# A change to a kernel

A Trainium2 kernel in raw Bass. Each change is traced through the code before it is run; then its result is given, and at the end why.

## The inputs

From the reference program:

~~~python
D_MODEL = 1024
BATCH = 1
SEQ = 1024
DEPTH = 1
MEM_LEN = 256
HEAD_DIM = 64
SB_HEADS = 8
FOX_HEADS = 8
MEM_HEADS = 4
SB_WIDTH = SB_HEADS * HEAD_DIM
FOX_WIDTH = FOX_HEADS * HEAD_DIM
MEM_WIDTH = MEM_HEADS * HEAD_DIM
MIX_WIDTH = SB_WIDTH + FOX_WIDTH + MEM_WIDTH
TOTAL_HEADS = SB_HEADS + FOX_HEADS + MEM_HEADS
IN_WIDTH = 3 * SB_WIDTH + 3 * FOX_WIDTH + FOX_HEADS + MEM_WIDTH + MIX_WIDTH
Q_BLOCK = 128
EPS = 1e-6
kernel_name = "hybrid_stickbreak_fox_memxattn"
_drawn_inputs = setup_inputs
def setup_inputs(seed: int = 0) -> dict:
    key = jax.random.key(seed)
    ks = jax.random.split(key, 11)
    f32 = jnp.float32
    x = jax.random.normal(ks[0], (BATCH, SEQ, D_MODEL), f32)
    mem = jax.random.normal(ks[1], (BATCH, MEM_LEN, D_MODEL), f32)
    norm_w = 1.0 + 0.02 * jax.random.normal(ks[2], (DEPTH, D_MODEL), f32)
    w_in = jax.random.normal(ks[3], (DEPTH, D_MODEL, IN_WIDTH), f32) * D_MODEL ** -0.5
    b_forget = 0.1 * jax.random.normal(ks[4], (DEPTH, FOX_HEADS), f32)
    mem_norm_w = 1.0 + 0.02 * jax.random.normal(ks[5], (DEPTH, D_MODEL), f32)
    w_mem_kv = jax.random.normal(ks[6], (DEPTH, D_MODEL, 2 * MEM_WIDTH), f32) * D_MODEL ** -0.5
    out_norm_w = 1.0 + 0.02 * jax.random.normal(ks[7], (DEPTH, MIX_WIDTH), f32)
    w_out = jax.random.normal(ks[8], (DEPTH, MIX_WIDTH, D_MODEL), f32) * MIX_WIDTH ** -0.5
    final_norm_w = 1.0 + 0.02 * jax.random.normal(ks[9], (D_MODEL,), f32)
    return {"x": x, "mem": mem, "norm_w": norm_w, "w_in": w_in, "b_forget": b_forget,
            "mem_norm_w": mem_norm_w, "w_mem_kv": w_mem_kv, "out_norm_w": out_norm_w,
            "w_out": w_out, "final_norm_w": final_norm_w}
def setup_inputs(seed=0):
    import zlib
    import numpy as np
    out = dict(_drawn_inputs(seed))
    spreads = {}
    factors = {'norm_w': 3.402,
     'b_forget': 3.965,
     'mem_norm_w': 7.793,
     'out_norm_w': 5.732,
     'final_norm_w': 2.849}
    for name, (base, spread) in spreads.items():
        noise = np.random.default_rng([zlib.crc32(name.encode()), seed]).standard_normal(out[name].shape)
        drawn = base * np.exp(spread * noise) if base else spread * noise
        out[name] = __import__('jax').numpy.asarray(drawn.astype(out[name].dtype))
    for name, factor in factors.items():
        out[name] = (out[name] * factor).astype(out[name].dtype)
    return out
~~~

## The kernel

This version passes the check below. Parts that the changes do not touch are left out, as marked.

~~~python
from contextlib import ExitStack
import concourse.bass as bass
from concourse import mybir
ALU = mybir.AluOpType
ACT = mybir.ActivationFunctionType
AX_X = mybir.AxisListType.X
F32 = mybir.dt.float32
F32R = mybir.dt.float32r
I32 = mybir.dt.int32
P = 128
D = 1024
S = 1024
KT = D // P
NB = S // P
HD = 64
NPAIR = 4
MPAIR = 2
MEM = 256
MB = MEM // P
NT_OUT = 2 * NPAIR + MPAIR
FH = 8
CW = 512
EPS = 1e-6
SCALE = HD ** -0.5
LOWEST = -3.0e38
UNITS = 2 * NB
EXP_LAG = 1
T_LAG = 2
PV_LAG = {"sb": 3, "fx": 3, "last": 3, "mm": 4}
RING = 3
LIGHT = 2.0
HEAD = 2
FIRST_TILES = 3
TURN_TILES = 8
MEM_TILE0 = FIRST_TILES + TURN_TILES * (NPAIR - 1) + 5
N_TILES = MEM_TILE0 + 2 * MPAIR + 2 * MPAIR
FIRST_PIECES = 2 * FIRST_TILES + 2
TURN_PIECES = 24
RSQRT_STEPS = 4 + 3 * 3
TURN_STEPS = 2 * RSQRT_STEPS + 4 * 1 + 4 * 3 + 2 * 6
def tile_pieces(what, tile):
    return [(what, tile, 0, 8), (what, tile, 1, 8)]
QKV_PIECES = tile_pieces("K", 0) + tile_pieces("Q", 1) + tile_pieces("V", 2) + [("VT", None, 0, 1), ("VT", None, 1, 1)]
FIRST_ORDER = [("K", 0, 0, 8), ("Q", 1, 0, 8), ("K", 0, 1, 8), ("Q", 1, 1, 8)] + QKV_PIECES[4:]
SB_PIECES = QKV_PIECES + tile_pieces("G0", 3) + tile_pieces("G1", 4)
FX_PIECES = QKV_PIECES
LAST_PIECES = ([("memT", None, g, 1) for g in range(4)]
               + [("memK", 0, 0, 4), ("memK", 1, 1, 4), ("memV", 2, 0, 4), ("memV", 3, 1, 4)]
               + tile_pieces("memQ0", 4) + tile_pieces("memQ1", 5) + tile_pieces("memG0", 6))
PIECES = {"sb": SB_PIECES, "fx": FX_PIECES, "last": LAST_PIECES, "mm": tile_pieces("memG1", 7)}
TAIL = {"sb": 1, "fx": 3, "last": 1, "mm": 0}
N_UNITS = {"sb": UNITS, "fx": UNITS, "last": UNITS, "mm": 2 * UNITS}
STEPS = {k: n + PV_LAG[k] for k, n in N_UNITS.items()}
MEM_STEP = 4
ACTIVE = {"sb": (HEAD, STEPS["sb"]), "fx": (HEAD, STEPS["fx"]), "last": (MEM_STEP + 2, UNITS + 1), "mm": (HEAD, 24)}
WO_STEP = {2: 0, 4: 1, 6: 2, 9: 3, 25: 4, 26: 5, 28: 6, 30: 7, 32: 8, 34: 9}
Y_STEP = {24: 0, 27: 1}
def plan(kind):
    pieces, tail = PIECES[kind], TAIL[kind]
    n_steps = STEPS[kind]
    inside = pieces[:len(pieces) - tail]
    total = sum(p[3] for p in inside)
    ends, at = [], 0
    for p in inside:
        at += p[3]
        ends.append(at)
    first, behind = ACTIVE[kind]
    def weight(s):
        if not first <= s < behind:
            return 0
        return 1 if kind == "mm" else LIGHT - Causal.width(s) / S if s < UNITS else LIGHT
    weights = [weight(s) for s in range(n_steps)]
    issued = [round(total * sum(weights[:s + 1]) / sum(weights)) for s in range(n_steps)]
    parts = [issued[s] - (issued[s - 1] if s else 0) for s in range(n_steps)]
    done = [[q for q, e in enumerate(ends) if (issued[s - 1] if s else 0) < e <= issued[s]] for s in range(n_steps)]
    return parts, done, list(range(len(inside), len(pieces)))
def head_block(u, kind=None):
    if kind == "mm":
        return u // NB, u % NB
    v = u // 2
    return (0, v) if u % 2 == 0 else (1, NB - 2 - 2 * (v // 2) + v % 2)
def early_row(kind, step):
    row = step - (STEPS[kind] - HEAD)
    return row if row >= 0 else None
class Causal:
    @staticmethod
    def width(u):
        return (head_block(u)[1] + 1) * P
    @staticmethod
    def count(u):
        return -(-Causal.width(u) // CW)
    @staticmethod
    def before(u):
        return sum(Causal.count(v) for v in range(u))
class Memory:
    @staticmethod
    def width(u):
        return MEM
    @staticmethod
    def count(u):
        return 1
    @staticmethod
    def before(u):
        return u
def spans(width):
    return [(c, min(c + CW, width)) for c in range(0, width, CW)]
def hybrid_layer(nc, x, mem, w_tiles, w_forget, w_out, norm_w, mem_norm_w, out_norm_w, b_forget,
                 final_norm_w, out):
    yT_dram = nc.dram_tensor("yT_dram", (NT_OUT, P, S), F32, kind="Internal").ap()
    negL_dram = nc.dram_tensor("negL_dram", (FH, S), F32, kind="Internal").ap()
    with ExitStack() as ctx:
        def sb(name, shape, dt=F32):
            return ctx.enter_context(nc.sbuf_tensor(name, shape, dt))
        def sem(name):
            return ctx.enter_context(nc.semaphore(name))
        hT = sb("hT", [P, 2, KT, S], F32R)
        sb_heads = sb("sb_heads", [P, 8 * S], F32R)
        fx_heads = sb("fx_heads", [P, 8 * S], F32R)
        w_raw = sb("w_raw", [P, KT * P])
        w_parts = sb("w_parts", [P, 2, 2, KT * P], F32R)
        pT = sb("pT", [P, 3, 2, CW], F32R)
        work = sb("work", [P, 6, S])
        negL = sb("negL", [P, 2, S])
        y = sb("y", [P, NB, 2, HD])
        silu = sb("silu", [P, 2, S])
        diag = sb("diag", [P, 2, P])
        o_tmp = sb("o_tmp", [P, 4, HD])
        ident = sb("ident", [P, P])
        out_g = sb("out_g", [P, NT_OUT])
        in_g = sb("in_g", [P, KT])
        mem_g = sb("mem_g", [P, KT])
        b_f = sb("b_f", [FH, 1])
        peak = sb("peak", [P, 4 * RING])
        npeak = sb("npeak", [P, 2 * UNITS])
        rowsum = sb("rowsum", [P, 2 * UNITS])
        rinv = sb("rinv", [P, 4])
        ssq = sb("ssq", [P, MPAIR, NB, 2])
        rs = sb("rs", [P, 3, 2 * UNITS])
        banks = ctx.enter_context(nc.psum_tensor("banks", [P, 8, CW], F32))
        S_BANK, T_BANK, O_BANK, PJ_BANK = 0, 3, 5, 6
        def q_of(region):
            return region[:, 0:2 * S].rearrange("p (h t) -> p h t", h=2)
        def k_of(region):
            return region[:, 2 * S:6 * S].rearrange("p (h l t) -> p h l t", h=2, l=2)
        def v_of(region):
            return region[:, 6 * S:8 * S].rearrange("p (b h c) -> p b h c", b=NB, h=2)
        def v_raw(c):
            return silu[:, 0, c * CW:(c + 1) * CW]
        mem_k = sb_heads[:, 0:2 * S].rearrange("p (h l t) -> p h l t", h=4, l=2)
        mem_q = sb_heads[:, 2 * S:6 * S].rearrange("p (h t) -> p h t", h=4)
        memT = sb_heads[:, 2 * S:6 * S].rearrange("p (l k t) -> p l k t", l=2, k=KT)
        mem_v = sb_heads[:, 6 * S:7 * S].rearrange("p (b h c) -> p b h c", b=MB, h=4)
        forget_hi = fx_heads[:, 0:KT * FH]
        forget_lo = fx_heads[:, KT * FH:2 * KT * FH]
        mem_rows = [work[:, RING + b, :] for b in range(MB)]
        y2 = work[:, RING, :].rearrange("p (b h c) -> p b h c", b=NB, h=2)
        y_of = [y[:, :, :, :], y2]
        hT_flat = hT[:, :, :, :].rearrange("p l k t -> p (l k t)")
        wo_at = [(fx_heads, 2 * D * j) for j in range(4)] + [(hT_flat, 2 * D * j) for j in range(NT_OUT - 4)]
        wo_hl = [r[:, a:a + 2 * D].rearrange("p (l n) -> p l n", l=2) for r, a in wo_at]
        wo_raw = [w_raw[:, :], work[:, RING + 1, :], work[:, RING + 2, :]]
        y_raw = [negL[:, b, :] for b in range(2)]
        YW = 2 * NPAIR * P
        y_at = 2 * D * (NT_OUT - 4)
        y_hl = [hT_flat[:, y_at + 2 * YW * b:y_at + 2 * YW * (b + 1)].rearrange("p (l j t) -> p l j t", l=2, j=2 * NPAIR)
                for b in range(2)]
        mem_hl = sb_heads[:, 4 * S:8 * S].rearrange("p (l j t) -> p l j t", l=2, j=MPAIR)
        x_rows = [work[:, i, :] for i in range(6)] + [silu[:, i, :] for i in range(2)]
        y_flat = y[:, :, :, :].rearrange("p a b c -> p (a b c)")
        f_u, f_a, f_m, f_one = work[0:FH, 2, :], y_flat[0:FH, :], silu[0:FH, 1, :], work[0:FH, 5, :]
        res = [work[:, i, :] for i in range(RING)]
        final_g = y_flat
        squares = work[:, RING, :]
        consts_in, w_in_dma, wf_in = sem("consts_in"), sem("w_in_dma"), sem("wf_in")
        x_in = [sem(f"x_in{b}") for b in range(NB)]
        ident_zero, ident_done = sem("ident_zero"), sem("ident_done")
        x_ssq, x_scaled = sem("x_ssq"), sem("x_scaled")
        xT_ready, xT_hi, xT_lo = sem("xT_ready"), sem("xT_hi"), sem("xT_lo")
        wf_hi, wf_lo, f_logit = sem("wf_hi"), sem("wf_lo"), sem("f_logit")
        f_abs, f_exp, f_ln, f_scan, negL_out, negL_in = (sem("f_abs"), sem("f_exp"), sem("f_ln"), sem("f_scan"),
                                                         sem("negL_out"), sem("negL_in"))
        w_hi, w_lo = sem("w_hi"), sem("w_lo")
        piece_ready, piece_hi, piece_done, k_dup = sem("piece_ready"), sem("piece_hi"), sem("piece_done"), sem("k_dup")
        s_ready, sb_read, fx_read = sem("s_ready"), sem("sb_read"), sem("fx_read")
        fail_masked, beta_masked, scanned, sb_p = sem("fail_masked"), sem("beta_masked"), sem("scanned"), sem("sb_p")
        diag_ready, fx_max, fx_p = sem("diag_ready"), sem("fx_max"), sem("fx_p")
        t_ready, t_hi, t_lo, pv_done = sem("t_ready"), sem("t_hi"), sem("t_lo"), sem("pv_done")
        o_lo, o_read, o_done, y_ready, y_out = sem("o_lo"), sem("o_read"), sem("o_done"), sem("y_ready"), sem("y_out")
        gate_sig = sem("gate_sig")
        mem_in, mem_ssq, mem_rstd, mem_scaled, mem_evac = (sem("mem_in"), sem("mem_ssq"), sem("mem_rstd"),
                                                           sem("mem_scaled"), sem("mem_evac"))
        wo_in, wo_hi, wo_lo = [sem(f"wo_in{i}") for i in range(3)], sem("wo_hi"), sem("wo_lo")
        yb_in, xb_in, fin_in = [sem("yb_in0"), sem("yb_in1")], [sem(f"xb_in{i}") for i in range(RING)], sem("fin_in")
        my_hi, my_lo = sem("my_hi"), sem("my_lo")
        yb_hi, yb_lo, proj_out, res_sum, res_ssq, res_done = (sem("yb_hi"), sem("yb_lo"), sem("proj_out"), sem("res_sum"),
                                                              sem("res_ssq"), sem("res_done"))
        stored = [sem(f"stored{i}") for i in range(RING)]
        dve_step = sem("dve_step")
        def tile_no(kind, it, j):
            if kind == "sb":
                return it * TURN_TILES + (FIRST_TILES + j)
            if kind == "fx":
                return it * TURN_TILES + (FIRST_TILES + 5 + j)
            return MEM_TILE0 + j
        SB_N, LAST_N = 14, 16
        def piece_no(kind, it, q):
            if kind == "sb":
                return it * TURN_PIECES + (FIRST_PIECES + q)
            if kind in ("fx", "last"):
                return it * TURN_PIECES + (FIRST_PIECES + SB_N + q)
            return FIRST_PIECES + (NPAIR - 1) * TURN_PIECES + SB_N + LAST_N + q
        def hi_no(kind, it, q):
            turn, n = TURN_PIECES - 2 * 4, sum(p[0] != "V" for p in PIECES[kind][:q])
            if kind == "sb":
                return it * turn + (FIRST_PIECES - 2 + n)
            if kind in ("fx", "last"):
                return it * turn + (FIRST_PIECES - 2 + SB_N - 4 + n)
            return FIRST_PIECES - 2 + (NPAIR - 1) * turn + SB_N - 4 + LAST_N - 2 + n
        def bank_of(kind, it, q):
            return PJ_BANK + q % 2
        def chunk_no(kind, it, g):
            return it * 48 + g if kind == "sb" else it * 48 + (24 + g) if kind != "mm" else 48 * NPAIR + g
        group_no = chunk_no
        def unit_no(kind, it, u):
            return it * UNITS + u if kind != "mm" else NPAIR * UNITS + u
        def half_no(kind, it, h):
            return it * 8 + h if kind == "sb" else it * 8 + (4 + h) if kind != "mm" else 8 * NPAIR + h
        def pair_no(kind, it):
            return it * 2 if kind == "sb" else it * 2 + 1 if kind != "mm" else 2 * NPAIR
        def out_tile(kind, it, pair):
            return it if kind == "sb" else it + NPAIR if kind != "mm" else 2 * NPAIR + pair
        def side_of(kind, pair):
            return 0 if kind == "sb" else 1 if kind != "mm" else pair
        def pairs_of(kind):
            return MPAIR if kind == "mm" else 1
        def geometry(kind):
            return Memory if kind == "mm" else Causal
        def tile_parity(kind, it, j):
            if kind == "sb":
                return (FIRST_TILES + j) % 2
            if kind == "fx":
                return (FIRST_TILES + 5 + j) % 2
            return tile_no(kind, it, j) % 2
        def region_of(kind):
            return sb_heads if kind == "sb" else fx_heads
        def target_of(kind):
            return fx_heads if kind == "sb" else sb_heads
        def closes_tile(piece):
            return piece[1] is not None and (piece[0] in ("memK", "memV") or piece[2] == 1)
        def wait_alone(eng, what, value):
            value = value if isinstance(value, int) else eng.to_reg(value)
            eng.wait_ge(consts_in, 64)
            eng.wait_ge(what, value)
        block = ctx.enter_context(nc.Block())
        @block.sync
        def _(sp):
            def wait(what, value):
                wait_alone(sp, what, value)
            def load_tile(n):
                wait(w_hi, n)
                wait(w_lo, n)
                sp.dma_start(w_raw[:, :], w_tiles[bass.ds(n, 1), :, :]).then_inc(w_in_dma, 16)
            def copy_keys(region, n_piece):
                wait(piece_done, n_piece + 1)
                k = k_of(region)
                sp.dma_start(k[HD:P, 0, :, :].bitcast(F32), k[0:HD, 0, :, :].bitcast(F32)).then_inc(k_dup, 16)
                sp.dma_start(k[0:HD, 1, :, :].bitcast(F32), k[HD:P, 1, :, :].bitcast(F32)).then_inc(k_dup, 16)
            def phase(kind, it):
# ... lines 269 to 274 left out
                for q, piece in enumerate(pieces):
# ... lines 276 to 278 left out
                    if closes_tile(piece):
                        n = tile_no(kind, it, piece[1])
                        if kind in ("sb", "fx") or n + 3 < N_TILES:
                            load_tile(n + 3)
                        if piece[0] == "K":
                            copy_keys(target_of(kind), piece_no(kind, it, q))
                        tiles += 1
                        if tiles == 1 and kind in ("fx", "last"):
                            wait(y_out, (it * 2 + 1) * 16)
                if kind == "last":
# ... lines 289 to 293 left out
                sp.dma_start(yT_dram[bass.ds(out_tile(kind, it, 0), 1), :, :], silu[:, side_of(kind, 0), :]).then_inc(y_out, 16)
                if kind in ("fx", "last"):
                    wait(y_out, (it * 2 + 2) * 16)
            def load_w_out(j):
                if j >= 3:
                    sp.wait_ge(wo_hi, j - 2)
                    sp.wait_ge(wo_lo, j - 2)
                sp.dma_start(wo_raw[j % 3], w_out[j * P:(j + 1) * P, :]).then_inc(wo_in[j % 3], 16)
            def load_y(m):
                if m >= 2:
                    sp.wait_ge(yb_lo, m - 1)
                sp.dma_start(y_raw[m % 2].rearrange("p (j t) -> p j t", j=2 * NPAIR),
                             yT_dram[0:2 * NPAIR, :, m * P:(m + 1) * P].rearrange("j p t -> p j t")).then_inc(yb_in[m % 2], 16)
            def load_x(m):
                if m >= RING:
                    sp.wait_ge(stored[m % RING], 16 * (m // RING))
                sp.dma_start(res[m % RING], x[0, m * P:(m + 1) * P, :]).then_inc(xb_in[m % RING], 16)
# ... lines 311 to 327 left out
            with sp.Fori(0, NPAIR - 1) as it:
                phase("sb", it)
                phase("fx", it)
            phase("sb", NPAIR - 1)
            phase("last", NPAIR - 1)
# ... lines 333 to 355 left out
        def _(pe):
            def project(n, parity, c, bank):
                w = w_parts[:, parity, :, :].rearrange("p l (k c) -> p l k c", k=KT)
                pe.wait_ge(w_lo, n + 1)
                tok = slice(c * CW, (c + 1) * CW)
                for k in range(KT):
                    o = banks[:, bank, :]
                    pe.matmul(o, w[:, 0, k, :], hT[:, 0, k, tok], start=(k == 0), stop=False)
                    pe.matmul(o, w[:, 0, k, :], hT[:, 1, k, tok], start=False, stop=False)
                    mm = pe.matmul(o, w[:, 1, k, :], hT[:, 0, k, tok], start=False, stop=(k == KT - 1))
                    if k == KT - 1:
                        mm.then_inc(piece_ready, 1)
                    yield
            def transpose_values(c, bank):
                for b in range(4):
                    mm = pe.transpose(banks[:, bank, b * P:(b + 1) * P], v_raw(c)[:, b * P:(b + 1) * P], ident[:, :])
                mm.then_inc(piece_ready, 1)
# ... lines 373 to 459 left out
            def values(kind, it, u):
# ... lines 461 to 464 left out
                half = u // 4
                if u == 0 and kind in ("sb", "fx", "last"):
                    pe.wait_ge(piece_done, it * TURN_PIECES + (FIRST_PIECES + (0 if kind == "sb" else 8)))
                if u % 4 == 0 and half:
# ... lines 469 to 493 left out
            def head(kind, it):
                for i in range(HEAD):
                    first_scores(kind, it, i)
            def phase(kind, it, following=None):
                pieces = PIECES[kind]
                issue, done, last = plan(kind)
                work_left = parts_of(kind, it)
                for i in range(HEAD, STEPS[kind]):
                    if i < N_UNITS[kind]:
                        scores(kind, it, i)
# ... lines 504 to 541 left out
            def transpose_x(c, k):
                g = c * KT + k
                if g >= 2:
                    pe.wait_ge(xT_lo, g - 1)
                for b in range(4):
                    mm = pe.transpose(banks[:, T_BANK + g % 2, b * P:(b + 1) * P], x_rows[4 * c + b][:, k * P:(k + 1) * P],
                                      ident[:, :])
                mm.then_inc(xT_ready, 1)
            def forget_logits():
                pe.wait_ge(wf_lo, 1)
                for c in range(2):
                    tok = slice(c * CW, (c + 1) * CW)
                    for k in range(KT):
                        f = slice(k * FH, (k + 1) * FH)
                        o = banks[0:FH, S_BANK + c, :]
                        pe.matmul(o, forget_hi[:, f], hT[:, 0, k, tok], start=(k == 0), stop=False)
                        pe.matmul(o, forget_hi[:, f], hT[:, 1, k, tok], start=False, stop=False)
                        mm = pe.matmul(o, forget_lo[:, f], hT[:, 0, k, tok], start=False, stop=(k == KT - 1))
                    mm.then_inc(f_logit, 1)
# ... lines 561 to 580 left out
            with pe.Fori(0, NPAIR - 1) as it:
                phase("sb", it, ("fx", it))
                phase("fx", it, ("sb", it + 1))
            phase("sb", NPAIR - 1, ("last", NPAIR - 1))
            phase("last", NPAIR - 1, ("mm", 0))
# ... lines 586 to 592 left out
        def _(act):
            def split_hi(n, parity):
                act.wait_ge(w_in_dma, (n + 1) * 16)
                act.activation(w_parts[:, parity, 0, :], w_raw[:, :], ACT.Copy).then_inc(w_hi, 1)
# ... lines 597 to 634 left out
            def evacuate_and_split(kind, it, q):
                pieces = PIECES[kind]
                evacuate(kind, it, pieces[q], piece_no(kind, it, q), bank_of(kind, it, q))
                if closes_tile(pieces[q]):
                    n = tile_no(kind, it, pieces[q][1])
                    if kind in ("sb", "fx") or n + 2 < N_TILES:
                        split_hi(n + 2, tile_parity(kind, it, pieces[q][1]))
            def sigmoids(it, u):
                h, tb = head_block(u)
                if u >= RING:
                    act.wait_ge(t_ready, it * 48 + Causal.before(u - RING + 1))
                for i, (c0, c1) in enumerate(spans(Causal.width(u))):
                    g = Causal.before(u) + i
                    act.wait_ge(s_ready, chunk_no("sb", it, g) + 1)
                    src = banks[:, S_BANK + g % 3, 0:c1 - c0]
                    act.activation(work[:, u % RING, c0:c1], src, ACT.Sigmoid, scale=-1.0)
                    act.activation(work[:, RING + u % RING, c0:c1], src, ACT.Sigmoid).then_inc(sb_read, 1)
            def exponentials(kind, it, u):
                act.wait_ge(fx_max, unit_no(kind, it, u) + 1)
                h, tb = head_block(u, kind)
                p = work[:, u % RING, 0:geometry(kind).width(u)]
                if kind == "mm":
                    if u >= RING:
                        act.wait_ge(t_ready, group_no(kind, it, u - RING) + 1)
                    act.activation(p, banks[:, S_BANK + u % 3, 0:MEM], ACT.Exp, bias=npeak[:, u:u + 1],
                                   accum_out=rowsum[:, u:u + 1]).then_inc(fx_p, 1)
                else:
                    act.activation(p, p, ACT.Exp, bias=npeak[:, u:u + 1], accum_out=rowsum[:, u:u + 1]).then_inc(fx_p, 1)
            def upper_parts(kind, it, u):
                geo = geometry(kind)
                n_sb = geo.width(u) // P
                for i in range((n_sb + 3) // 4):
                    g = geo.before(u) + i
                    n = min(4, n_sb - 4 * i) * P
                    act.wait_ge(t_ready, group_no(kind, it, g) + 1)
                    if g >= 3:
                        act.wait_ge(pv_done, group_no(kind, it, g) - 2)
                    act.activation(pT[:, g % 3, 0, 0:n], banks[:, T_BANK + g % 2, 0:n],
                                   ACT.Copy).then_inc(t_hi, 1)
            def output_lo(kind, it, half):
                geo = geometry(kind)
                act.wait_ge(pv_done, group_no(kind, it, geo.before(4 * half + 4)))
                if half:
                    act.wait_ge(o_done, half_no(kind, it, half))
                act.activation(o_tmp[:, :, :], banks[:, O_BANK, :].rearrange("p (b c) -> p b c", b=4)[:, :, HD:P],
                               ACT.Copy).then_inc(o_lo, 1)
            def mem_norm(stage):
                if stage == 0:
                    act.wait_ge(mem_in, 16 * MB)
                    for b in range(MB):
                        act.activation(work[:, RING + 2, :], mem_rows[b], ACT.Square, accum_out=rs[:, 2, b:b + 1]).then_inc(mem_ssq, 1)
                        act.wait_ge(mem_ssq, b + 1)
                else:
                    act.wait_ge(mem_rstd, 1)
                    for b in range(MB):
                        act.activation(mem_rows[b], mem_rows[b], ACT.Copy, scale=rs[:, 1, b:b + 1]).then_inc(mem_scaled, 1)
            def w_out_hi(j):
                act.wait_ge(wo_in[j % 3], 16 * (j // 3 + 1))
                act.activation(wo_hl[j][:, 0, :], wo_raw[j % 3], ACT.Copy).then_inc(wo_hi, 1)
            def y_hi(m):
                act.wait_ge(yb_in[m % 2], 16 * (m // 2 + 1))
                if m >= 2:
                    act.wait_ge(proj_out, m - 1)
                act.activation(y_hl[m % 2][:, 0, :, :], y_raw[m % 2].rearrange("p (j t) -> p j t", j=2 * NPAIR),
                               ACT.Copy).then_inc(yb_hi, 1)
            def first_parts(kind, it, i):
                if kind == "sb":
                    if i < N_UNITS[kind]:
                        sigmoids(it, i)
                elif 0 <= i - EXP_LAG < N_UNITS[kind]:
                    exponentials(kind, it, i - EXP_LAG)
            def head(kind, it):
                for i in range(HEAD):
                    first_parts(kind, it, i)
            def phase(kind, it, following=None):
                pieces = PIECES[kind]
                issue, done, last = plan(kind)
                for i in range(HEAD, STEPS[kind]):
                    first_parts(kind, it, i)
                    if following and early_row(kind, i) is not None:
                        if early_row(kind, i) == (0 if following[0] == "sb" else EXP_LAG):
                            act.wait_ge(t_ready, chunk_no(*following, 0))
                        first_parts(*following, early_row(kind, i))
                    if kind == "last" and MEM_STEP <= i < MEM_STEP + 2:
                        mem_norm(i - MEM_STEP)
                    if kind == "mm" and i in WO_STEP:
                        w_out_hi(WO_STEP[i])
# ... lines 722 to 731 left out
            def square(b):
                act.wait_ge(x_in[b], 16)
                if b:
                    act.wait_ge(x_ssq, b)
                act.activation(y_flat, x_rows[b], ACT.Square, accum_out=ssq[:, 0, b, 0:1]).then_inc(x_ssq, 1)
            def x_hi(c, k):
                act.wait_ge(xT_ready, c * KT + k + 1)
                act.activation(hT[:, 0, k, c * CW:(c + 1) * CW], banks[:, T_BANK + k % 2, :], ACT.Copy,
                               scale=in_g[:, k:k + 1]).then_inc(xT_hi, 1)
# ... lines 741 to 751 left out
            for q, piece in enumerate(FIRST_ORDER):
                evacuate("fx", 0, piece, q, PJ_BANK + q % 2)
                if q == 0:
                    for k in range(KT):
# ... lines 756 to 764 left out
            with act.Fori(0, NPAIR - 1) as it:
                phase("sb", it, ("fx", it))
                phase("fx", it, ("sb", it + 1))
            phase("sb", NPAIR - 1, ("last", NPAIR - 1))
            phase("last", NPAIR - 1, ("mm", 0))
# ... lines 770 to 782 left out
        def _(pool):
            fill_one, fill_zero, fill_lowest = pool.to_reg(1.0), pool.to_reg(0.0), pool.to_reg(LOWEST)
            def split_lo(n, parity):
                pool.wait_ge(w_hi, n + 1)
                pool.tensor_tensor(w_parts[:, parity, 1, :], w_raw[:, :], w_parts[:, parity, 0, :].bitcast(F32),
                                   ALU.subtract).then_inc(w_lo, 1)
            def masks(it, u):
                h, tb = head_block(u)
                wait_alone(pool, sb_read, it * 24 + Causal.before(u + 1))
                blk = slice(tb * P, (tb + 1) * P)
                f, b = work[:, u % RING, blk], work[:, RING + u % RING, blk]
                pool.affine_select(out=f, in_=f, compare_op=ALU.is_gt, fill=fill_one, base=0, pattern=[[-1, P]],
                                   channel_multiplier=1).then_inc(fail_masked, 1)
                pool.affine_select(out=b, in_=b, compare_op=ALU.is_gt, fill=fill_zero, base=0, pattern=[[-1, P]],
                                   channel_multiplier=1).then_inc(beta_masked, 1)
            def diagonal(kind, it, u):
                h, tb = head_block(u, kind)
                if u >= 2:
                    wait_alone(pool, fx_read, it * 24 + Causal.before(u - 1))
                pool.affine_select(out=diag[:, u % 2, :], in_=negL[:, h, tb * P:(tb + 1) * P], compare_op=ALU.is_ge,
                                   fill=fill_lowest, base=0, pattern=[[-1, P]], channel_multiplier=1).then_inc(diag_ready, 1)
            def maybe_split(kind, it, q):
                pieces = PIECES[kind]
                if closes_tile(pieces[q]):
                    n = tile_no(kind, it, pieces[q][1])
                    if kind in ("sb", "fx") or n + 2 < N_TILES:
                        split_lo(n + 2, tile_parity(kind, it, pieces[q][1]))
            def head(kind, it):
                for i in range(HEAD):
                    mask(kind, it, i)
            def mask(kind, it, i):
                if kind in ("fx", "last") and i == 0:
                    wait_alone(pool, negL_in, it * 32 + 32)
                if kind == "sb" and i < UNITS:
                    masks(it, i)
                elif kind in ("fx", "last") and i < UNITS:
                    diagonal(kind, it, i)
            def phase(kind, it, following=None):
                issue, done, last = plan(kind)
                for i in range(HEAD, STEPS[kind]):
                    mask(kind, it, i)
                    if following and early_row(kind, i) is not None:
                        mask(*following, early_row(kind, i))
                    for q in done[i]:
                        maybe_split(kind, it, q)
                for q in last:
                    maybe_split(kind, it, q)
# ... lines 830 to 840 left out
            with pool.Fori(0, NPAIR - 1) as it:
                phase("sb", it, ("fx", it))
                phase("fx", it, ("sb", it + 1))
            phase("sb", NPAIR - 1, ("last", NPAIR - 1))
            phase("last", NPAIR - 1, ("mm", 0))
# ... lines 846 to 850 left out
        def _(dve):
            steps = {"base": 0, "n": 0}
            def link(ins):
                steps["n"] += 1
                ins.then_inc(dve_step, 1)
                dve.wait_ge(dve_step, steps["base"] + steps["n"])
            def rsqrt(v, n, mean, last=None):
                r, half, t = rs[:, 0, 0:n], rs[:, 2, 0:n], rs[:, 1, 0:n]
                link(dve.tensor_scalar(half, v, 1.0 / mean, EPS, ALU.mult, ALU.add))
                link(dve.tensor_scalar(t.bitcast(I32), half.bitcast(I32), 1, None, ALU.logical_shift_right))
                link(dve.tensor_scalar(r.bitcast(I32), t.bitcast(I32), -1.0, float(0x5F3759DF), ALU.mult, ALU.add))
                link(dve.tensor_scalar(half, half, -0.5, None, ALU.mult))
                for _ in range(3):
                    link(dve.tensor_tensor(t, r, r, ALU.mult))
                    link(dve.tensor_tensor(t, t, half, ALU.mult))
                    link(dve.scalar_tensor_tensor(out=r, in0=t, scalar=1.5, in1=r, op0=ALU.add, op1=ALU.mult))
# ... lines 867 to 877 left out
                def scaled(dst, s, hi):
                    return dve.scalar_tensor_tensor(out=dst, in0=s, scalar=SCALE, in1=hi.bitcast(F32), op0=ALU.mult, op1=ALU.subtract)
# ... lines 880 to 914 left out
            def stick(kind, it, u):
                w = Causal.width(u)
                f, b = work[:, u % RING, :], work[:, RING + u % RING, :]
                dve.wait_ge(fail_masked, it * UNITS + (u + 1))
                left = f[:, w - 1:0:-1]
                dve.tensor_tensor_scan(left, left, left, 1.0, ALU.mult, ALU.bypass).then_inc(scanned, 1)
                dve.wait_ge(beta_masked, it * UNITS + (u + 1))
                dve.wait_ge(scanned, it * UNITS + (u + 1))
                dve.tensor_tensor(b[:, 0:w - 1], b[:, 0:w - 1], f[:, 1:w], ALU.mult).then_inc(sb_p, 1)
            def logits(kind, it, u):
                h, tb = head_block(u, kind)
                if u >= RING:
                    dve.wait_ge(t_ready, group_no(kind, it, Causal.before(u - RING + 1)))
                dve.wait_ge(diag_ready, it * UNITS + (u + 1))
                start, n = LOWEST, 4 * (u % RING)
                for i, (c0, c1) in enumerate(spans(Causal.width(u))):
# ... lines 931 to 947 left out
            def mem_max(kind, it, u):
                dve.wait_ge(s_ready, chunk_no(kind, it, u) + 1)
                top = peak[:, 4 * (u % RING):4 * (u % RING) + 1]
                link(dve.reduce_max(top, banks[:, S_BANK + u % 3, 0:MEM], AX_X))
                dve.tensor_scalar(npeak[:, u:u + 1], top, -1.0, None, ALU.mult).then_inc(fx_max, 1)
            def rows(kind, it, u):
                (stick if kind == "sb" else mem_max if kind == "mm" else logits)(kind, it, u)
            def head(kind, it):
                for u in range(HEAD):
                    rows(kind, it, u)
            def phase(kind, it, following=None):
# ... lines 959 to 961 left out
                def piece(q):
                    evacuate(kind, pieces[q], piece_no(kind, it, q), hi_no(kind, it, q), bank_of(kind, it, q),
                             it * 32 + 16 if kind == "fx" else None)
                def lower_parts(u):
                    n_sb = geo.width(u) // P
                    for i in range((n_sb + 3) // 4):
                        g = geo.before(u) + i
                        n = min(4, n_sb - 4 * i) * P
                        dve.wait_ge(t_hi, group_no(kind, it, g) + 1)
                        part = pT[:, g % 3, :, 0:n]
                        dve.tensor_tensor(part[:, 1, :], banks[:, T_BANK + g % 2, 0:n], part[:, 0, :].bitcast(F32),
                                          ALU.subtract).then_inc(t_lo, 1)
                def output(half):
# ... lines 975 to 995 left out
                    ins.then_inc(o_done, 1)
                for i in range(HEAD, STEPS[kind]):
                    early = early_row(kind, i) if following else None
                    if i < N_UNITS[kind] and kind != "sb":
                        rows(kind, it, i)
                    if early is not None and following[0] != "sb":
                        if early == 0 and following[0] != "mm":
                            dve.wait_ge(t_ready, chunk_no(*following, 0))
                        rows(*following, early)
                    if kind == "last" and i == MEM_STEP + 1:
                        dve.wait_ge(mem_ssq, MB)
                        rsqrt(rs[:, 2, 0:MB], MB, D)
# ... lines 1008 to 1021 left out
                dve.wait_ge(o_done, half_no(kind, it, N_UNITS[kind] // 4 - 1) + 1)
                rsqrt(ssq[:, 0:n_pairs, :, :].rearrange("p a b h -> p (a b h)"), UNITS * n_pairs, HD)
                for pair in range(n_pairs):
                    yv = y_of[pair].rearrange("p b h c -> p (b h) c")
                    r = rs[:, 0, UNITS * pair:UNITS * (pair + 1)]
                    ins = dve.tensor_tensor(yv, yv, r.unsqueeze(2).broadcast_to((P, UNITS, HD)), ALU.mult)
                ins.then_inc(y_ready, 1)
                for q in last:
# ... lines 1030 to 1037 left out
            def y_lo(m):
                dve.wait_ge(yb_hi, m + 1)
                dve.tensor_tensor(y_hl[m % 2][:, 1, :, :], y_raw[m % 2].rearrange("p (j t) -> p j t", j=2 * NPAIR),
                                  y_hl[m % 2][:, 0, :, :].bitcast(F32), ALU.subtract).then_inc(yb_lo, 1)
            def scale_x(c):
                dve.wait_ge(x_ssq, 4 * (c + 1))
                if c:
                    dve.wait_ge(x_scaled, 4)
                rsqrt(ssq[:, 0, 4 * c:4 * c + 4, 0], 4, D)
                for b in range(4):
                    row = x_rows[4 * c + b]
                    dve.tensor_scalar(row, row, rs[:, 0, b:b + 1], None, ALU.mult).then_inc(x_scaled, 1)
            def x_lo(c, k):
                cols = slice(c * CW, (c + 1) * CW)
                dve.wait_ge(xT_hi, c * KT + k + 1)
                dve.scalar_tensor_tensor(out=hT[:, 1, k, cols], in0=banks[:, T_BANK + k % 2, :], scalar=in_g[:, k:k + 1],
                                         in1=hT[:, 0, k, cols].bitcast(F32), op0=ALU.mult, op1=ALU.subtract).then_inc(xT_lo, 1)
            def forget_gates():
                dve.wait_ge(f_logit, 2)
                for c in range(2):
                    link(dve.tensor_scalar(f_u[:, c * CW:(c + 1) * CW], banks[0:FH, S_BANK + c, :], b_f[:, 0:1], None, ALU.add))
                dve.scalar_tensor_tensor(out=f_a, in0=f_u, scalar=-1.0, in1=f_u, op0=ALU.mult, op1=ALU.max).then_inc(f_abs, 1)
                link(dve.tensor_scalar(f_m, f_u, -1.0, 0.0, ALU.mult, ALU.max))
                link(dve.memset(f_one, 1.0))
                dve.wait_ge(f_ln, 1)
                link(dve.tensor_tensor(f_m, f_m, f_a, ALU.add))
                dve.tensor_tensor_scan(f_m, f_one, f_m, 0.0, ALU.mult, ALU.add).then_inc(f_scan, 1)
# ... lines 1065 to 1069 left out
            for q, piece in enumerate(FIRST_ORDER):
                evacuate("fx", piece, q, sum(p[0] != "V" for p in FIRST_ORDER[:q]), PJ_BANK + q % 2)
                if q == 0:
                    for k in range(KT):
# ... lines 1074 to 1078 left out
            with dve.Fori(0, NPAIR - 1) as it:
                steps["base"], steps["n"] = it * TURN_STEPS + before_loop, 0
                phase("sb", it, ("fx", it))
                phase("fx", it, ("sb", it + 1))
                assert steps["n"] == TURN_STEPS, steps["n"]
            steps["base"], steps["n"] = before_loop + (NPAIR - 1) * TURN_STEPS, 0
# ... lines 1085 to 1105 left out
def kernel(x, mem, norm_w, w_in, b_forget, mem_norm_w, w_mem_kv, out_norm_w, w_out, final_norm_w):
# ... lines 1107 to 1110 left out
    def tiles(w, starts):
        w = np.asarray(w)
        return [w[:, s:s + P].reshape(KT, P, P).transpose(1, 0, 2).reshape(P, KT * P) for s in starts]
# ... lines 1114 to 1134 left out
    args = [nc.dram_tensor(k, v.shape, mb.dt.from_np(v.dtype), kind="ExternalInput").ap() for k, v in arrays.items()]
    args.append(nc.dram_tensor("out_y", (1, S, D), F32, kind="ExternalOutput").ap())
# ... lines 1137 to 1140 left out
~~~

## The check

Each version is built for the chip and then run in the instruction-level simulator with its race detector on. The run must end, and the outputs must be finite and agree with the reference within bounds. A version can fail by a data race, a semaphore race, a deadlock, NaN or inf, wrong values, a read of memory that it has not written, or a refusal by the build. The simulator fills memory that was never written with NaN and refuses most reads of bytes that still belong to an earlier tile. The race detector takes semaphore waits and drains, with what follows from them, as order. Queue order serves between TensorE's matmuls and transposes, except in the row-tile case below; on another engine it does not order a compute instruction's write after an earlier compute instruction's read, whatever the distance. It also counts as data races, when nothing orders them, two engines on one PSUM bank and 32-partition quadrant, reads included; two matmuls from different row tiles of one tiling mode into one bank and quadrant; and two Pool instructions in which different Q7 cores both read or both write the same 16 partitions, the cores being counted from each operand's start partition. A wait on an engine's compute instruction covers its earlier compute instructions. Most reads of SBUF or PSUM bytes last written under another tensor's name are refused, padding included.

## Change 1, to the kernel above

~~~diff
--- before.py
+++ after.py
@@ -28,7 +28,7 @@
 T_LAG = 2
 PV_LAG = {"sb": 3, "fx": 3, "last": 3, "mm": 4}
 RING = 3
-LIGHT = 2.0
+LIGHT = 3.0
 HEAD = 2
 FIRST_TILES = 3
 TURN_TILES = 8
@@ -48,7 +48,7 @@
                + [("memK", 0, 0, 4), ("memK", 1, 1, 4), ("memV", 2, 0, 4), ("memV", 3, 1, 4)]
                + tile_pieces("memQ0", 4) + tile_pieces("memQ1", 5) + tile_pieces("memG0", 6))
 PIECES = {"sb": SB_PIECES, "fx": FX_PIECES, "last": LAST_PIECES, "mm": tile_pieces("memG1", 7)}
-TAIL = {"sb": 1, "fx": 3, "last": 1, "mm": 0}
+TAIL = {"sb": 1, "fx": 4, "last": 1, "mm": 0}
 N_UNITS = {"sb": UNITS, "fx": UNITS, "last": UNITS, "mm": 2 * UNITS}
 STEPS = {k: n + PV_LAG[k] for k, n in N_UNITS.items()}
 MEM_STEP = 4
~~~

### Trace

1. The hunks, without judgement.
   - Hunk 1: `LIGHT` goes 2.0 to 3.0. `plan` uses it in `weight` for sb, fx and last, so it moves the steps at which projection parts go out and banks 6 and 7 are evacuated. The "mm" weights are a constant 1.
   - Hunk 2: `TAIL["fx"]` goes 3 to 4. The `last` list of fx becomes q = 4..7 (V0, V1, VT0, VT1) instead of 5..7. `inside` becomes K0, K1, Q0, Q1. Piece numbers, `bank_of` and `hi_no` depend on q only, so they stay.

2. Weights for fx. `ACTIVE["fx"]` is (2, 19). Widths over S for steps 2..15, in eighths, are 2, 8, 3, 5, 4, 6, 5, 3, 6, 4, 7, 1, 8, 2, which sum to 64, or 8.0. Seventeen steps are active.
   - Before: 34 - 8 = 26 in all, with `total` 5*8 = 40. Cumulative weight is 20 at step 15, 22 at 16, 24 at 17 and 26 at 18, so `issued` is 31, 34, 37, 40.
   - After: 51 - 8 = 43, with `total` 32. Cumulative weight is 34 at step 15, 37 at 16, 40 at 17 and 43 at 18, so `issued` is 25, 28, 30, 32.

3. Where the pieces end. `ends` after the change is 8, 16, 24, 32. Q0 ends at step 15 (23 issued at step 14, 25 at 15). Q1 (q = 3, end 32) falls in `done[18]`. Before the change the end of 32 lay between 31 and 34, so Q1 was in `done[16]`.

4. Who needs Q1? fx runs `phase("fx", it, ("sb", it + 1))`, and `early_row("fx", 17)` = 0, `early_row("fx", 18)` = 1. The fx pieces go to `sb_heads`, which the next sb phase reads.
   - Row 0: `head_block(0)` = (0, 0), tokens 0..127. That needs only the first halves, K0 and Q0, which are complete.
   - Row 1: `head_block(1)` = (1, 6), query tokens 768..895. These lie in `c = 1`, which is Q1. Width 896 also needs K1, whose end of 16 comes earlier.
   Row 1 at step 18 therefore needs a piece whose last part goes out in step 18.

5. Is Q1 nevertheless evacuated before the step 18 row? On ScalarE the loop body begins with `first_parts(kind, it, i)`, then `first_parts(*following, early_row(kind, i))`. The evacuations can only stand in the left-out lines of the body below them. Pool has the same printed order: `mask(*following, ...)` and then `for q in done[i]`. At step 18 ScalarE thus runs `sigmoids(it + 1, 1)` first, which does `act.wait_ge(s_ready, chunk_no("sb", it, g) + 1)` with g = 1 and 2. Only after it comes the evacuation of Q1.

6. Following that wait. `s_ready` for chunk 1 comes from TensorE's scores of row 1, which read Q1. `first_scores` and the bodies of `evacuate` are left out. If the scores wait for the piece, the cycle is: ScalarE waits for `s_ready`, TensorE waits for the evacuation of Q1, and that needs ScalarE's upper part (`piece_hi`, counted by `hi_no` for every piece but V). ScalarE is still held in `sigmoids`. TensorE may even stop before issuing Q1's last two parts. If a single wait at row 0 covers all four pieces, the stop comes one step sooner: at step 17 only 28 of 32 parts are out and `sigmoids(it + 1, 0)` is held. If no wait existed, the read of `q_of(sb_heads)` would come before its write and take old values. `values` shows printed waits on `piece_done`, so a guarded read is the likelier form.

7. Can the two waits overtake each other? The Trainium skill's PSUM page gives ScalarE a strict FIFO queue, so the later evacuation cannot pass the held `sigmoids`. The cycle does not depend on timing and is met in the first loop trip, `it = 0`.

8. The tail itself. V0, V1, VT0, VT1 take banks 6, 7, 6, 7. The tile still closes at q = 5, and the `values` of the next sb wait for `FIRST_PIECES` plus all 24 pieces of the turn. Moving V0 late opens nothing in the printed lines; its bank wait is left out.

9. The other effects of `LIGHT`.
   - sb: `inside` holds 74 parts and Q1 ends at 32, near the middle, well before step 17.
   - last: active 6..16, with all inside pieces done by step 16, and `mem_norm` at steps 4 and 5 still precedes the memT parts.
   These two close.

10. Weighing. The first fault is Q1 of fx completing in step 18 while the early row 1 of the next sb needs it in that same step, with ScalarE ordered row first. The forecast is that engines wait on each other for ever in the first turn; wrong values from the old Q1 in `sb_heads` are the lesser alternative, should the unseen scores carry no adequate wait.

Verdict before the run: it deadlocks (chance of passing: 4 in 100).

### Result

The version deadlocked.

~~~text
DeadlockException: Deadlock detected!
simulate(): machine quiescent with 8 timeline(s) still parked — deadlock:
  Core 0: DVE waits for ACT, ACT waits for PE, PE waits for DVE.
  The program has branches, so an instruction said to be still to come may never run.
  Core 0: DVE is stuck at I-7066 (TensorTensor, kernel.py:972): t_hi (Sem144) is 47 and must be >= 48. ACT I-4534 (Activation, kernel.py:672) adds 1 on each pass of its loop, and ACT is stuck in that loop at I-5036; 127 more instructions would add to it.
  Core 0: ACT is stuck at I-5036 (RegisterAlu, just before kernel.py:650): t_ready (Sem143) is 47 and must be >= 48. PE I-753 (Matmult, kernel.py:457) adds 1 on each pass of its loop, and PE is stuck in that loop at I-8448; 127 more instructions would add to it.
  Core 0: PE is stuck at I-8448 (FusedRegOps, just before kernel.py:440): piece_done (Sem131) is 25 and must be >= 26. DVE I-6285 (TensorTensor, kernel.py:887) adds 1 on each pass of its loop, and DVE is stuck in that loop at I-7066; 59 more instructions would add to it.
  Core 0: PL is stuck at I-5957 (TensorScalarAffineSelect, kernel.py:794): sb_read (Sem134) is 24 and must be >= 25. ACT I-4530 (Activation, kernel.py:651) adds 1 on each pass of its loop, and ACT is stuck in that loop at I-5036; 44 more instructions would add to it.
  Core 0: SP is stuck at I-217 (EventSemaphore, just before kernel.py:262): w_hi (Sem127) is 11 and must be >= 12. ACT I-4593 (Activation, kern
~~~

## Trying a fix

Step 6, in its row 0 form: TensorE waits for `piece_done` 26, which is 22 + 3 + 1, Q1 of fx; it is 25. ScalarE's 48 is the early-row `t_ready` wait, and DVE's `t_hi` 48 follows it. Q1 must end by step 16.

~~~diff
--- before.py
+++ after.py
@@ -53,5 +53,5 @@
 STEPS = {k: n + PV_LAG[k] for k, n in N_UNITS.items()}
 MEM_STEP = 4
-ACTIVE = {"sb": (HEAD, STEPS["sb"]), "fx": (HEAD, STEPS["fx"]), "last": (MEM_STEP + 2, UNITS + 1), "mm": (HEAD, 24)}
+ACTIVE = {"sb": (HEAD, STEPS["sb"]), "fx": (HEAD, UNITS + 1), "last": (MEM_STEP + 2, UNITS + 1), "mm": (HEAD, 24)}
 WO_STEP = {2: 0, 4: 1, 6: 2, 9: 3, 25: 4, 26: 5, 28: 6, 30: 7, 32: 8, 34: 9}
 Y_STEP = {24: 0, 27: 1}
~~~

With fx active in steps 2 to 16, the weights sum to 37 and `issued` reaches 29 at step 15 and 32 at step 16. Q1 then falls in `done[16]`, as before the change, ahead of row 0 at step 17. `LIGHT` and the tail of four stay, and no count moves. The remaining risk is V0 in the tail, whose bank and `silu` waits are left out; they likely depend on q alone. Chance of passing: 86 in 100.

The patched version passed the check.

The run confirms that the patch removes the deadlock and that no second fault lay behind it; it was not run on a chip. The patch cures the fault and keeps both lines of the change. It gives up fx projection parts in steps 17 and 18, packing 32 parts into steps 2 to 16. The forecast's "likely depend on q alone" was a guess at left-out lines; the passing run bears out only that V0 is safe in the tail.

## Why change 1 failed

The rule comes from the message's `piece_done` wait: TensorE passes early row 0 of the next sb phase only once all four K and Q pieces of fx are done, although that row reads only the first halves. The wait stands in left-out lines; that it belongs to row 0 is inferred from the counts: `t_ready` is still 47, and ScalarE is at the wait for 48 that its code puts before that row. The last of them must therefore go out before that row's step.

Before the change, `inside` held 40 parts with V0 as its last piece, so Q1 ended at 32 of 40, in `done[16]`, one step ahead of the row. Taking V0 out made Q1 the last piece, and the last piece ends where the active range ends. `LIGHT` does not decide it: at 2.0 with the old range, `issued` is 27, 30, 32 at steps 16 to 18 (recounted, not run).

A chip would hang as well. The Trainium skill's page on debugging hangs lists unsatisfiable semaphore waits as a cause.

The trace in hindsight. The forecast was right. Steps 2 and 3 decided it: their counts 25, 28, 30, 32 and Q1 in `done[18]` recount correctly. Step 5 is false in "At step 18 ScalarE thus runs `sigmoids(it + 1, 1)` first": ScalarE stops at step 17, before row 0, and `sb_read` is still 24. Step 10 is false in calling row 1's need at step 18 "The first fault": row 1 does read Q1, but the wait met first is row 0's, one step sooner. The main cycle of step 6, with ScalarE waiting for `s_ready`, and the "held `sigmoids`" of step 7 are false too. Step 6 held the true case as an alternative, "a single wait at row 0 covers all four pieces", but put ScalarE in `sigmoids(it + 1, 0)`; the engine stands at the early row's `t_ready` wait ahead of it. Step 6 rested on left-out lines. The result settles its doubt whether the scores wait at all, and shows a deadlock. The patched version passed with `LIGHT` at 3.0 and the tail at 4, so neither had to be undone.

To carry over. When pieces leave the interleaved part of a phase, or its active steps change, recompute the step at which each remaining piece ends, and compare it with the first early row of the next phase, whose wait may cover more pieces than that row reads.
